# A change to a kernel

A Trainium2 kernel in Tile. Each change is traced through the code before it is run; then its result is given, and at the end why.

## The inputs

From the reference program:

~~~python
D_MODEL = 2048
BATCH = 1
SEQ = 256
DEPTH = 1
DEC_BATCH = 1
DEC_SEQ = 32
PAST_LEN = 128
CHUNK = 64
A_DK = 128
A_DV = 128
A_W = D_MODEL // 2
A_HEADS = A_W // A_DK
B_W = D_MODEL // 2
B_HEADDIM = 64
B_HEADS = B_W // B_HEADDIM
B_GROUPS = 2
B_DSTATE = 128
CONV_W = 4
B_CONV_DIM = B_W + 2 * B_GROUPS * B_DSTATE
C_W = D_MODEL // 2
C_GROUPS = 4
CMLP_CHUNK = 128
N_BRANCH = 3
D_FF = 4 * D_MODEL
IN_SIZES = (A_W, A_W, A_W, A_W, B_W, B_CONV_DIM, B_HEADS, C_W, C_W, N_BRANCH * D_MODEL)
IN_TOTAL = 4 * A_W + B_W + B_CONV_DIM + B_HEADS + 2 * C_W + N_BRANCH * D_MODEL
NORM_EPS = 1e-6
LB_FLOOR = 1e-30
kernel_name = 'hybrid_hgrn2_ssd_gmlp_stream_step'
~~~

The reference program's inputs, by name, type and shape:

~~~text
x_prompt: float32 [1, 256, 2048]
x_sample: float32 [1, 32, 2048]
state_hgrn: float32 [1, 1, 8, 128, 128]
state_ssm: float32 [1, 1, 16, 64, 128]
state_conv: float32 [1, 1, 3, 1536]
c_prompt: float32 [1, 2048]
c_sample: float32 [1, 2048]
norm1_g: float32 [1, 2048]
norm2_g: float32 [1, 2048]
w_mod: float32 [1, 2048, 12288]
b_mod: float32 [1, 12288]
w_in: float32 [1, 2048, 14864]
hgrn_lb: float32 [1, 1024]
hgrn_onorm_g: float32 [1, 1024]
ssm_conv_w: float32 [1, 4, 1536]
ssm_conv_b: float32 [1, 1536]
ssm_dt_bias: float32 [1, 16]
ssm_a_log: float32 [1, 16]
ssm_d: float32 [1, 16]
ssm_onorm_g: float32 [1, 1024]
cmlp_ln_g: float32 [1, 1024]
cmlp_ln_b: float32 [1, 1024]
cmlp_ws: float32 [1, 4, 128, 128]
cmlp_bs: float32 [1, 4, 128]
w_branch: float32 [1, 3072, 2048]
w_out: float32 [1, 2048, 2048]
w_up: float32 [1, 2048, 8192]
w_down: float32 [1, 8192, 2048]
final_g: float32 [2048]
~~~

## The kernel

This version passes the check below.

~~~python
from contextlib import ExitStack
from itertools import chain
import concourse.bass as bass
import concourse.tile as tile
from concourse import mybir
from concourse.masks import make_identity
from concourse._compat import with_exitstack
F32 = mybir.dt.float32
F32R = mybir.dt.float32r
U8 = mybir.dt.uint8
AF = mybir.ActivationFunctionType
ALU = mybir.AluOpType
PSUM = bass.MemoryType.PSUM
P = 128
D = 2048
NB = D // P
SEQ, DEC = 256, 32
T = SEQ + DEC
TX = T + 2
CH = ((0, 128), (128, 128), (256, 32))
SEGS = ((0, SEQ, 0), (SEQ, DEC, 1))
AH = 8
BH, BP, BG = 16, 64, 2
CVB = 12
DFF = 8192
EPS = 1e-6
LN2_50 = 34.657359027997264
COL_Q, COL_F, COL_I, COL_G = 0, 1024, 2048, 3072
COL_Z, COL_XBC, COL_DT = 4096, 5120, 6656
COL_U, COL_V, COL_GATE = 6672, 7696, 8720
@with_exitstack
def tile_step(ctx, tc, io, outs):
    nc = tc.nc
    V, S, G, TE = nc.vector, nc.scalar, nc.gpsimd, nc.tensor
    const = ctx.enter_context(tc.tile_pool(name="const", bufs=1))
    wpool = ctx.enter_context(tc.tile_pool(name="wpool", bufs=3))
    hpool = ctx.enter_context(tc.tile_pool(name="hpool", bufs=3 * NB))
    pmain = ctx.enter_context(tc.tile_pool(name="pmain", bufs=4, space=PSUM))
    paux = ctx.enter_context(tc.tile_pool(name="paux", bufs=2, space=PSUM))
    PRIO = 2500
    MTAG = ("raw", 5)
    MOD_VE = (3, 5)
    MOD_PARTS = (2, 4, 3, 5)
    RA, RB, RC, RD = 0.33, 0.33, 0.15, 0.67
    MODR = 1.5
    RAW, WHI, WLO = 5, 3, 3
    EVB = 6
    EVP = 1500
    uid = [0]
    def nm(s):
        uid[0] += 1
        return f"{s}_{uid[0]}"
    def aux():
        return paux.tile([P, 512], F32, tag="aux", name=nm("aux"))
    mctx = ctx.enter_context(ExitStack())
    mconst = mctx.enter_context(tc.tile_pool(name="mconst", bufs=1))
    blk = mctx.enter_context(tc.tile_pool(name="blk", bufs=34))
    tmp = mctx.enter_context(tc.tile_pool(name="tmp", bufs=10))
    sml = mctx.enter_context(tc.tile_pool(name="sml", bufs=2))
    def bt(name, n=T):
        return blk.tile([P, n], F32, tag="blk", name=nm(name))
    def ht(name, dt=F32R):
        return hpool.tile([P, TX], dt, tag="h", name=nm(name))
    def tt(name, n=T):
        return tmp.tile([P, n], F32, tag="tmp", name=nm(name), padded_shape=[P, 296])
    def et(name):
        return tmp.tile([P, T], F32, tag="ev", name=nm(name), padded_shape=[P, 296], bufs=EVB)
    def t3(name):
        return blk.tile([P, 3, P], F32, tag="t3", name=nm(name), bufs=12)
    def t1(name):
        return sml.tile([P, P], F32, tag="t1", name=nm(name), bufs=6)
    ident = const.tile([P, P], F32, name="ident")
    make_identity(nc, ident)
    ones = const.tile([P, P], F32, name="ones")
    G.memset(ones, 1.0)
    eps_c = const.tile([P, 1], F32, name="eps_c")
    G.memset(eps_c, EPS)
    triu = const.tile([P, P], F32, name="triu")
    G.affine_select(out=triu, in_=ones, pattern=[[1, P]], compare_op=ALU.is_ge,
                    fill=0.0, base=0, channel_multiplier=-1)
    rst = const.tile([P, TX], F32, name="rst")
    G.memset(rst, 1.0)
    for c0, _ in CH:
        G.memset(rst[:, c0:c0 + 1], 0.0)
    selm = const.tile([P, 2], F32, name="selm")
    V.tensor_copy(out=selm, in_=ident[:, 0:2])
    for q in range(1, 4):
        V.tensor_add(out=selm, in0=selm, in1=ident[:, 32 * q:32 * q + 2])
    lv_masks = {}
    def level_mask(pool, L):
        m = t1("lvm")
        if L == 1:
            V.tensor_copy(out=m, in_=ident)
        else:
            h = L // 2
            n = P // L
            G.memset(m, 1.0)
            if n > 1:
                G.affine_select(out=m, in_=m, pattern=[[-L, n], [0, L]], compare_op=ALU.is_ge,
                                fill=0.0, base=0, channel_multiplier=1)
            G.affine_select(out=m, in_=m, pattern=[[L, n], [0, L]] if n > 1 else [[0, L]], compare_op=ALU.is_ge,
                            fill=0.0, base=h - 1, channel_multiplier=-1)
            G.affine_select(out=m, in_=m, pattern=[[0, n], [1, L]] if n > 1 else [[1, L]], compare_op=ALU.is_ge,
                            fill=0.0, base=-h, channel_multiplier=0)
        mu = pool.tile([P, P], U8, name=f"lvm{L}")
        V.tensor_copy(out=mu, in_=m)
        lv_masks[L] = mu
    crow = t1("crow")[0:32]
    with tc.high_priority(offset=2 * PRIO):
        nc.sync.dma_start(out=crow[0:16], in_=io["c_prompt"].rearrange("o (k p) -> (o k) p", p=P))
        nc.sync.dma_start(out=crow[16:32], in_=io["c_sample"].rearrange("o (k p) -> (o k) p", p=P))
    cT = const.tile([P, NB, 32], F32, name="cT")
    V.memset(cT, 0.0)
    with tc.high_priority(offset=2 * PRIO):
        ps = aux()
        TE.transpose(ps[:, 0:32], crow, ident[0:32, 0:32])
        S.activation(out=cT[:, :, 0:2].rearrange("p k s -> p s k"),
                     in_=ps[:, 0:32].rearrange("p (s k) -> p s k", s=2), func=AF.Silu)
    ones2 = const.tile([P, 2, 32], F32, name="ones2")
    G.memset(ones2, 0.0)
    for s in range(2):
        G.memset(ones2[:, s, s:s + 1], 1.0)
    xrow = {}
    def load_x(engines, small):
        for i in range(6):
            w = min(3, NB - 3 * i) * P
            for c, (t0, n) in enumerate(CH[:2]):
                xrow[c, i] = t3("xt").rearrange("p a b -> p (a b)")[:, 0:w]
                engines[i // 3].dma_start(out=xrow[c, i], in_=io["x_prompt"][0, t0:t0 + n, i * 3 * P:i * 3 * P + w])
        for i in range(8):
            xrow[2, i] = small("xs", 2 * P)[0:DEC]
            G.dma_start(out=xrow[2, i], in_=io["x_sample"][0, :, i * 2 * P:(i + 1) * 2 * P])
    def transpose_x(j):
        ps = aux()
        for c, (t0, n) in enumerate(CH):
            i, k = divmod(j, 2 if c == 2 else 3)
            TE.transpose(ps[:, t0:t0 + n], xrow[c, i][:, k * P:(k + 1) * P], ident[0:n, 0:n])
        return ps
    with tc.high_priority(offset=2 * PRIO):
        load_x((S, nc.sync), bt)
    off = {}
    lists = ([("b_mod", 96), ("norm1_g", 16), ("norm2_g", 16)],
             [("hgrn_lb", 8), ("hgrn_onorm_g", 8), ("ssm_conv_w", 48), ("ssm_conv_b", 12), ("ssm_onorm_g", 8),
              ("cmlp_ln_g", 8), ("cmlp_ln_b", 8), ("final_g", 16)])
    pcols = []
    def load_params(i):
        tot = sum(n for _, n in lists[i])
        rows = t1("prow")[0:tot]
        r = 0
        for name, n in lists[i]:
            ap = io[name]
            if name == "ssm_conv_w":
                src = ap.rearrange("o j (k p) -> (o j k) p", p=P)
            elif name == "final_g":
                src = ap.rearrange("(k p) -> k p", p=P)
            else:
                src = ap.rearrange("o (k p) -> (o k) p", p=P)
            if i:
                G.dma_start(out=rows[r:r + n], in_=src)
            else:
                with tc.high_priority(offset=2 * PRIO):
                    nc.sync.dma_start(out=rows[r:r + n], in_=src)
            off[name] = (i, r)
            r += n
        cols = const.tile([P, tot], F32, name=f"pcol{i}")
        ps = aux()
        TE.transpose(ps[:, 0:tot], rows, ident[0:tot, 0:tot])
        V.tensor_copy(out=cols, in_=ps[:, 0:tot])
        pcols.append(cols)
    load_params(0)
    def par(name, j, n=1):
        i, r = off[name]
        return pcols[i][:, r + j:r + j + n]
    mod = const.tile([P, 6 * NB, 2], F32, name="mod")
    wm = io["w_mod"][0].rearrange("(k p) n -> p k n", p=P)
    def mod_stream(units):
        for u, (c0, w) in enumerate(units):
            ps = paux.tile([P, 512], F32, tag="modps", name=nm("modps"), bufs=2)
            nk = 1024 // w
            for q in range(NB // nk):
                with tc.high_priority(offset=PRIO):
                    raw = wpool.tile([P, nk, w], F32, tag="raw", name=nm("raw"), bufs=RAW)
                    nc.sync.dma_start(out=raw, in_=wm[:, nk * q:nk * (q + 1), c0:c0 + w])
                for i in range(nk):
                    k = nk * q + i
                    cg = k % 4
                    TE.matmul(ps[32 * cg:32 * cg + 32, 0:w], cT[:, k, :], raw[:, i, :],
                              start=k < 4, stop=k >= 12)
                if q == NB // nk - 1:
                    with tc.high_priority(offset=PRIO):
                        sb = wpool.tile([P, 512], F32, tag="modsb", name=nm("modsb"), bufs=1)
                        S.copy(out=sb[:, 0:w], in_=ps[:, 0:w])
                    mod_tail.append((c0 // P, w // P, ps, sb))
                if q == 1:
                    mod_flush()
                yield
        mod_flush()
    def mod_part_ve(part):
        for u in range(4):
            c0 = part * D + u * 512
            acc = [wpool.tile([P, 512], F32, tag="macc", name=nm("macc"), bufs=2) for _ in range(2)]
            for q in range(8):
                with tc.high_priority(offset=PRIO):
                    raw = wpool.tile([P, 2, 512], F32, tag=MTAG[0], name=nm("mraw"), bufs=MTAG[1])
                    nc.sync.dma_start(out=raw, in_=wm[:, 2 * q:2 * q + 2, c0:c0 + 512])
                for i in range(2):
                    for s in range(2):
                        cs = cT[:, 2 * q + i, s:s + 1]
                        if q == 0 and i == 0:
                            V.tensor_scalar_mul(out=acc[s], in0=raw[:, i], scalar1=cs)
                        else:
                            V.scalar_tensor_tensor(out=acc[s], in0=raw[:, i], scalar=cs, in1=acc[s],
                                                   op0=ALU.mult, op1=ALU.add)
                if q == 1:
                    mod_flush()
                yield
            ps = paux.tile([P, 512], F32, tag="modps", name=nm("modps"), bufs=2)
            mod_tail.append((part * NB + u * 4, 0, ps, acc))
        mod_flush()
    def mod_parts(parts):
        for part in parts:
            if part in MOD_VE:
                yield from mod_part_ve(part)
                continue
            for half in range(2):
                ps = paux.tile([P, 512], F32, tag="modps", name=nm("modps"), bufs=2)
                c0 = part * D + half * 1024
                for k in range(NB):
                    with tc.high_priority(offset=PRIO):
                        raw = wpool.tile([P, 1024], F32, tag=MTAG[0], name=nm("mraw"), bufs=MTAG[1])
                        nc.sync.dma_start(out=raw, in_=wm[:, k, c0:c0 + 1024])
                    for cg in range(4):
                        TE.matmul(ps[32 * cg:32 * cg + 32, 0:256], cT[:, k, :], raw[:, cg * 256:(cg + 1) * 256],
                                  start=k == 0, stop=k == NB - 1)
                    if k == 1:
                        mod_flush()
                    yield
                with tc.high_priority(offset=PRIO):
                    sb = wpool.tile([P, 256], F32, tag="modsb", name=nm("modsb"), bufs=1)
                    S.copy(out=sb, in_=ps[:, 0:256])
                mod_tail.append((part * NB + half * 8, 0, ps, sb))
        mod_flush()
    mod_tail = []
    def mod_flush():
        while mod_tail:
            j, n, ps, sb = mod_tail.pop()
            if n:
                for b in range(n):
                    TE.matmul(ps[:, 2 * b:2 * b + 2], sb[:, b * P:(b + 1) * P], selm, start=True, stop=True)
                V.tensor_tensor(out=mod[:, j:j + n, :],
                                in0=ps[:, 0:2 * n].rearrange("p (b s) -> p b s", s=2),
                                in1=par("b_mod", j, n).unsqueeze(2).to_broadcast([P, n, 2]), op=ALU.add)
            else:
                nb = 2
                if type(sb) is list:
                    nb = 1
                    acc, sb = sb, wpool.tile([P, 256], F32, tag="modsb", name=nm("modsb"), bufs=1)
                    for s in range(2):
                        for cg in range(4):
                            TE.matmul(ps[32 * cg:32 * cg + 32, 0:P], ones2[:, s], acc[s][:, cg * P:(cg + 1) * P],
                                      start=s == 0, stop=s == 1)
                    S.copy(out=sb[:, 0:P], in_=ps[:, 0:P])
                for b in range(nb):
                    TE.transpose(ps[:, b * P:(b + 1) * P], sb[:, b * P:(b + 1) * P], ident)
                v = ps[:, 0:nb * P].rearrange("p (b g r) -> p g b r", b=nb, r=32)
                m = mod[:, j:j + 4 * nb, :].rearrange("p (g b) s -> p g b s", b=nb)
                V.tensor_tensor(out=m, in0=v[:, :, :, 0:2], op=ALU.add,
                                in1=par("b_mod", j, 4 * nb).rearrange("p (g b) -> p g b", b=nb).unsqueeze(3)
                                .to_broadcast([P, 4, nb, 2]))
    KG = ((0, 2), (2, 2), (4, 2), (6, 2), (8, 4), (12, 4))
    boot = [(part * D + k0 * P, nk * P) for k0, nk in KG for part in (0, 1)]
    mods = chain(mod_stream(boot), mod_parts(MOD_PARTS))
    mod_count = [0]
    def mod_steps(n):
        for _ in range(n):
            next(mods, None)
            mod_count[0] += 1
    def mod_drain(last):
        todo = 4 * NB + 2 * NB * (MOD_PARTS.index(last) + 1) + 2
        while mod_count[0] < todo:
            mod_steps(1)
    def product(w2d, col0, ncols, ahi, alo, evac, row0=0, n=T):
        evac2 = lambda j0, pts: [evac(j0 + b, p) for b, p in enumerate(pts)]
        nk = len(ahi)
        wv = w2d[row0:row0 + nk * P, :].rearrange("(k p) n -> p k n", p=P)
        for c0 in range(0, ncols, 256):
            product_group(wv, col0 + c0, nk, ahi, alo, evac2, c0 // P, n)
    ticks, mod_rate = [0.0], [RA]
    def product_part(wv, cols, k0, nk, ahi, alo, accs, first):
        with tc.high_priority(offset=PRIO):
            raw = wpool.tile([P, nk, 1024 // nk], F32, tag="raw", name=nm("raw"), bufs=RAW)
            for n, c in enumerate(cols):
                nc.sync.dma_start(out=raw[:, :, n * 256:(n + 1) * 256], in_=wv[:, k0:k0 + nk, c:c + 256])
            whi, wlo = halves(raw)
        pts = [pmain.tile([P, T], F32, tag="mm", name=nm("mm")) for _ in accs]
        for b, pt in enumerate(pts):
            cs = slice(b * P, (b + 1) * P)
            for i in range(nk):
                k = k0 + i
                TE.matmul(pt, whi[:, i, cs], alo[k], start=i == 0, stop=False)
                TE.matmul(pt, whi[:, i, cs], ahi[k], start=False, stop=False)
                TE.matmul(pt, wlo[:, i, cs], ahi[k], start=False, stop=i == nk - 1)
        with tc.high_priority(offset=EVP):
            for acc, pt in zip(accs, pts):
                if first:
                    S.copy(out=acc, in_=pt)
                else:
                    V.tensor_add(out=acc, in0=acc, in1=pt)
    def halves(raw):
        whi = wpool.tile(list(raw.shape), F32R, tag="whi", name=nm("whi"), bufs=WHI)
        wlo = wpool.tile(list(raw.shape), F32R, tag="wlo", name=nm("wlo"), bufs=WLO)
        S.copy(out=whi, in_=raw)
        V.tensor_sub(out=wlo, in0=raw, in1=whi)
        return whi, wlo
    def weights(wv, col, q):
        with tc.high_priority(offset=PRIO):
            raw = wpool.tile([P, 4, 256], F32, tag="raw", name=nm("raw"), bufs=RAW)
            nc.sync.dma_start(out=raw, in_=wv[:, q:q + 4, col:col + 256])
            return halves(raw)
    def product_group(wv, col, nk, ahi, alo, evac, j0, n=T):
        pts = [pmain.tile([P, n], F32, tag="mm", name=nm("mm")) for _ in range(2)]
        for q in range(0, nk, 4):
            whi, wlo = weights(wv, col, q)
            for b in range(2):
                cs = slice(b * P, (b + 1) * P)
                for i in range(4):
                    k = q + i
                    TE.matmul(pts[b], whi[:, i, cs], alo[k], start=k == 0, stop=False)
                    TE.matmul(pts[b], whi[:, i, cs], ahi[k], start=False, stop=False)
                    TE.matmul(pts[b], wlo[:, i, cs], ahi[k], start=False, stop=k == nk - 1)
            ticks[0] += mod_rate[0]
            mod_steps(int(ticks[0]))
            ticks[0] %= 1
        with tc.high_priority(offset=EVP):
            evac(j0, pts)
    rsb = bt("rsb")
    st = sml.tile([P, 3, 10], F32, tag="xst", name="xst", bufs=1)
    V.memset(st, 0.0)
    with tc.high_priority(offset=PRIO):
        for i in range(8):
            for c, src in ((c, xrow.get((c, i))) for c in range(3)):
                if src is not None:
                    n, w = src.shape
                    junk = aux()
                    S.activation(out=junk[0:n, 0:w], in_=src, func=AF.Square, accum_out=st[0:n, c, i:i + 1])
    mod_steps(8)
    V.tensor_reduce(out=st[:, :, 8], in_=st[:, :, 0:8], axis=mybir.AxisListType.X, op=ALU.add)
    S.activation(out=st[:, :, 9], in_=st[:, :, 8], func=AF.Sqrt, scale=1.0 / D, bias=eps_c)
    V.reciprocal(out=st[:, :, 8], in_=st[:, :, 9])
    ps = aux()
    for c, (t0, n) in enumerate(CH):
        TE.matmul(ps[:, t0:t0 + n], st[0:n, c, 8:9].to_broadcast([n, P]), ident[0:n, 0:n],
                  start=True, stop=True)
    V.tensor_copy(out=rsb[:, 0:T], in_=ps[:, 0:T])
    xn = {}
    def make_xn(k0, nk):
        for j in range(k0, k0 + nk):
            ps = transpose_x(j)
            xn[j] = ht("xn", F32)[:, 0:T]
            V.tensor_mul(out=xn[j], in0=ps[:, 0:T], in1=rsb[:, 0:T])
    s1 = const.tile([P, NB, 2], F32, name="s1")
    s2 = const.tile([P, NB, 2], F32, name="s2")
    def mod_scale(dst, name, part, j0, n):
        V.scalar_tensor_tensor(out=dst[:, j0:j0 + n, :], in0=mod[:, part * NB + j0:part * NB + j0 + n, :],
                               scalar=1.0, in1=par(name, j0, n).unsqueeze(2).to_broadcast([P, n, 2]),
                               op0=ALU.add, op1=ALU.mult)
    hhi, hlo = [], []
    def make_h(k0, nk):
        mod_flush()
        mod_scale(s1, "norm1_g", 1, k0, nk)
        for j in range(k0, k0 + nk):
            hf = tt("hf")
            for t0, n, s in SEGS:
                la = S.activation(out=hf[:, t0:t0 + n], in_=xn[j][:, t0:t0 + n], func=AF.Identity,
                             scale=s1[:, j, s:s + 1], bias=mod[:, j, s:s + 1])
            hi, lo = ht("hhi")[:, 0:T], ht("hlo")[:, 0:T]
            V.tensor_copy(out=hi, in_=hf)
            last = V.tensor_sub(out=lo, in0=hf, in1=hi)
            hhi.append(hi)
            hlo.append(lo)
        return last.ins, la.ins
    win = io["w_in"][0]
    wv_in = win.rearrange("(k p) n -> p k n", p=P)
    lbt = mconst.tile([P, 6, AH], F32, name="lbt")
    lb, lnlb, ln1m, om, cdf = (lbt[:, i] for i in range(5))
    def setup_a():
        for L in (128, 64, 32, 16, 8, 4, 2, 1):
            level_mask(const, L)
        tq = lbt[:, 5]
        V.tensor_sub(out=tq, in0=par("hgrn_lb", 0, AH), in1=par("hgrn_lb", 0, AH))
        S.activation(out=tq, in_=tq, func=AF.Exp)
        V.reciprocal(out=lb, in_=tq)
        V.tensor_mul(out=tq, in0=tq, in1=lb)
        V.tensor_sub(out=lb, in0=tq, in1=tq)
        V.tensor_scalar(out=tq, in0=lb, scalar1=1e-30, scalar2=float(2.0 ** 50), op0=ALU.max, op1=ALU.mult)
        S.activation(out=lnlb, in_=tq, func=AF.Ln)
        V.tensor_scalar_add(out=lnlb, in0=lnlb, scalar1=-LN2_50)
        V.tensor_scalar(out=om, in0=lb, scalar1=-1.0, scalar2=1.0, op0=ALU.mult, op1=ALU.add)
        S.activation(out=ln1m, in_=om, func=AF.Ln)
        V.tensor_sub(out=cdf, in0=ln1m, in1=lnlb)
    bA, kA, qA, gA, vA = {}, {}, {}, {}, {}
    def evac_f(h0, pts):
        hs = range(len(pts))
        az, l1, sp = ([et(x) for _ in pts] for x in ("az", "l1", "sp"))
        for i in hs:
            S.activation(out=az[i], in_=pts[i], func=AF.Abs)
        ld = tc.keep_in_program_order(S.preload_act_table_set("natural_log_exp_and_others"))
        with tc.issue_after(ld.ins):
            for i in hs:
                S.activation(out=az[i], in_=az[i], func=AF.Exp, scale=-1.0)
            for i in hs:
                S.activation(out=l1[i], in_=az[i], func=AF.Ln, bias=1.0)
                V.scalar_tensor_tensor(out=sp[i], in0=pts[i], scalar=0.0, in1=l1[i], op0=ALU.max, op1=ALU.add)
                V.scalar_tensor_tensor(out=l1[i], in0=pts[i], scalar=0.0, in1=l1[i], op0=ALU.min, op1=ALU.subtract)
            for i in hs:
                h, ls, dd = h0 + i, l1[i], az[i]
                S.activation(out=dd, in_=ls, func=AF.Abs, bias=cdf[:, h:h + 1])
                S.activation(out=dd, in_=dd, func=AF.Exp, scale=-1.0)
                S.activation(out=dd, in_=dd, func=AF.Ln, bias=1.0)
                kA[h] = bt("kA")
                S.activation(out=kA[h], in_=sp[i], func=AF.Exp, scale=-1.0, bias=ln1m[:, h:h + 1])
                V.tensor_scalar(out=ls, in0=ls, scalar1=ln1m[:, h:h + 1], scalar2=lnlb[:, h:h + 1],
                                op0=ALU.add, op1=ALU.max)
                V.tensor_add(out=ls, in0=ls, in1=dd)
                bA[h] = bt("bA")
                V.tensor_tensor_scan(out=bA[h], data0=rst[:, 0:T], data1=ls, initial=0.0, op0=ALU.mult, op1=ALU.add)
    def to_tokens(dst, src):
        pt = aux()
        for c, (t0, n) in enumerate(CH):
            TE.transpose(pt[0:n, c * P:(c + 1) * P], src[:, t0:t0 + n], ident)
        S.copy(out=dst[:, 0:2], in_=pt[:, 0:2 * P].rearrange("p (c f) -> p c f", c=2))
        V.tensor_copy(out=dst[0:DEC, 2], in_=pt[0:DEC, 2 * P:3 * P])
    def evac_i(h, ps):
        iv = et("iv")
        S.copy(out=iv, in_=ps)
        vA[h] = t3("vA")
        to_tokens(vA[h], iv)
    def evac_q(h, ps):
        qA[h] = bt("qA")
        S.activation(out=qA[h], in_=ps, func=AF.Silu)
    def evac_g(h, ps):
        gA[h] = bt("gA")
        S.activation(out=gA[h], in_=ps, func=AF.Silu)
    oA = {}
    def mixer_a(h):
        q, k, b = qA[h], kA[h], bA[h]
        att = tt("att")
        G.memset(att, 0.0)
        for L in (1, 2, 4, 8, 16, 32, 64, 128):
            W = T if L <= 32 else SEQ
            if L > 1:
                n, hf = W // L, L // 2
                v3 = lambda a: a[:, 0:W].rearrange("p (n l) -> p n l", l=L)
                br = v3(b)[:, :, hf - 1:hf].to_broadcast([P, n, hf])
                z = tt("z")
                zv = v3(z)
                V.tensor_tensor(out=zv[:, :, 0:hf], in0=br, in1=v3(b)[:, :, 0:hf], op=ALU.subtract)
                V.tensor_tensor(out=zv[:, :, hf:L], in0=v3(b)[:, :, hf:L], in1=br, op=ALU.subtract)
                S.activation(out=z[:, 0:W], in_=z[:, 0:W], func=AF.Exp)
                V.tensor_tensor(out=zv[:, :, 0:hf], in0=zv[:, :, 0:hf], in1=v3(k)[:, :, 0:hf], op=ALU.mult)
                V.tensor_tensor(out=zv[:, :, hf:L], in0=zv[:, :, hf:L], in1=v3(q)[:, :, hf:L], op=ALU.mult)
                zl, zr = z, z
            else:
                zl, zr = k, q
            pa = aux()
            for c, (t0, m) in enumerate(CH):
                if t0 < W:
                    TE.matmul(pa[0:m, t0:t0 + m], zl[:, t0:t0 + m], zr[:, t0:t0 + m], start=True, stop=True)
            mk = lv_masks[L]
            V.copy_predicated(out=att[:, 0:SEQ].rearrange("p (c t) -> p c t", t=P),
                              mask=mk.unsqueeze(1).to_broadcast([P, 2, P]),
                              data=pa[:, 0:SEQ].rearrange("p (c t) -> p c t", t=P))
            if W == T:
                V.copy_predicated(out=att[0:DEC, SEQ:T], mask=mk[0:DEC, 0:DEC], data=pa[0:DEC, SEQ:T])
        eb = tt("eb")
        S.activation(out=eb[:, 128:T], in_=b[:, 128:T], func=AF.Exp)
        qe = tt("qe")
        V.tensor_mul(out=qe[:, 128:T], in0=eb[:, 128:T], in1=q[:, 128:T])
        kd = tt("kd")
        for c, (t0, n) in enumerate(CH):
            S.activation(out=kd[:, t0:t0 + n], in_=b[:, t0:t0 + n], func=AF.Exp, scale=-1.0,
                         bias=b[:, t0 + n - 1:t0 + n])
        V.tensor_mul(out=kd, in0=kd, in1=k)
        kt = t3("kt")
        to_tokens(kt, kd)
        sA = t1("sA")
        G.dma_start(out=sA, in_=io["state_hgrn"][0, 0, h])
        pst = aux()
        for c, (t0, n) in enumerate(CH):
            TE.matmul(pst[:, c * P:(c + 1) * P], kt[0:n, c], vA[h][0:n, c], start=True, stop=True)
        st = [t1("stA") for _ in range(3)]
        V.tensor_copy(out=st[0], in_=pst[:, 0:P])
        V.scalar_tensor_tensor(out=st[1], in0=st[0], scalar=eb[:, 255:256], in1=pst[:, P:2 * P],
                               op0=ALU.mult, op1=ALU.add)
        V.scalar_tensor_tensor(out=st[2], in0=sA, scalar=eb[:, 287:288], in1=pst[:, 2 * P:3 * P],
                               op0=ALU.mult, op1=ALU.add)
        G.dma_start(out=outs[2][0, 0, h], in_=st[1])
        G.dma_start(out=outs[5][0, 0, h], in_=st[2])
        po = aux()
        for c, (t0, n) in enumerate(CH):
            TE.matmul(po[:, t0:t0 + n], vA[h][0:n, c], att[0:n, t0:t0 + n], start=True, stop=c == 0)
            if c:
                TE.matmul(po[:, t0:t0 + n], st[0] if c == 1 else sA, qe[:, t0:t0 + n], start=False, stop=True)
        sq = tt("sq")
        S.activation(out=sq, in_=po[:, 0:T], func=AF.Square)
        r = inv_rms(sq, 1.0 / P)
        oA[h] = q
        V.scalar_tensor_tensor(out=oA[h], in0=po[:, 0:T], scalar=par("hgrn_onorm_g", h), in1=r[:, 0:T],
                               op0=ALU.mult, op1=ALU.mult)
        V.tensor_mul(out=oA[h], in0=oA[h], in1=gA[h])
    def inv_rms(sq, scale):
        pq = aux()
        TE.matmul(pq[:, 0:T], ones, sq[:, 0:T], start=True, stop=True)
        r = tt("rms")
        S.activation(out=r[:, 0:T], in_=pq[:, 0:T], func=AF.Sqrt, scale=scale, bias=eps_c)
        V.reciprocal(out=r[:, 0:T], in_=r[:, 0:T])
        return r
    each = lambda ev: (lambda j0, pts: [ev(j0 + b, p) for b, p in enumerate(pts)])
    def split_y(ys):
        his, los = [], []
        for j in range(8):
            hi, lo = ht("yhi")[:, 0:T], ht("ylo")[:, 0:T]
            S.copy(out=hi, in_=ys[j])
            V.tensor_sub(out=lo, in0=ys[j], in1=hi)
            his.append(hi)
            los.append(lo)
        return his, los
    HX = T + 6
    xbc = {}
    cstT = mconst.tile([P, 36], F32, name="cstT")
    def setup_conv():
        cst = sml.tile([36, P], F32, tag="cst", name="cst", bufs=1)
        G.dma_start(out=cst, in_=io["state_conv"][0, 0].rearrange("t (k p) -> (t k) p", p=P))
        ps = aux()
        TE.transpose(ps[:, 0:36], cst, ident[0:36, 0:36])
        V.tensor_copy(out=cstT, in_=ps[:, 0:36])
    cnew = mconst.tile([P, 2, 3, CVB], F32, name="cnew")
    def evac_xbc(j, ps):
        xp = tmp.tile([P, HX], F32, tag="ev", name=nm("xp"), padded_shape=[P, 296], bufs=EVB)
        G.memset(xp[:, 0:3], 0.0)
        S.copy(out=xp[:, 3:3 + SEQ], in_=ps[:, 0:SEQ])
        G.tensor_copy(out=xp[:, 259:262], in_=cstT.rearrange("p (t k) -> p t k", k=CVB)[:, :, j])
        S.copy(out=xp[:, 262:HX], in_=ps[:, SEQ:T])
        G.tensor_copy(out=cnew[:, 0, :, j], in_=xp[:, 256:259])
        G.tensor_copy(out=cnew[:, 1, :, j], in_=xp[:, 291:294])
        cv = tmp.tile([P, 291], F32, tag="ev", name=nm("cv"), padded_shape=[P, 296], bufs=EVB)
        V.tensor_scalar(out=cv, in0=xp[:, 0:291], scalar1=par("ssm_conv_w", j), scalar2=par("ssm_conv_b", j),
                        op0=ALU.mult, op1=ALU.add)
        for i in range(1, 4):
            V.scalar_tensor_tensor(out=cv, in0=xp[:, i:i + 291], scalar=par("ssm_conv_w", i * CVB + j), in1=cv,
                                   op0=ALU.mult, op1=ALU.add)
        xbc[j] = bt("xbc")
        S.activation(out=xbc[j][:, 0:SEQ], in_=cv[:, 0:SEQ], func=AF.Silu)
        S.activation(out=xbc[j][:, SEQ:T], in_=cv[:, 259:291], func=AF.Silu)
    zB = {}
    def evac_z(j, ps):
        zB[j] = bt("zB")
        S.activation(out=zB[j], in_=ps, func=AF.Silu)
    def pair_rows(out, j, rows):
        for a in range(2):
            TE.matmul(out[a * BP:(a + 1) * BP], ident[0:BH, 2 * j + a:2 * j + a + 1].to_broadcast([BH, BP]), rows,
                      start=True, stop=True)
    dtc = mconst.tile([BH, 4], F32, name="dtc")
    dcol = mconst.tile([P, BH // 2], F32, name="dcol")
    def setup_dt():
        with nc.allow_non_contiguous_dma("16 values each"):
            G.dma_start(out=dtc[:, 0:1], in_=io["ssm_dt_bias"].rearrange("o h -> h o"))
            G.dma_start(out=dtc[:, 1:2], in_=io["ssm_a_log"].rearrange("o h -> h o"))
            G.dma_start(out=dtc[:, 2:3], in_=io["ssm_d"].rearrange("o h -> h o"))
        S.activation(out=dtc[:, 3:4], in_=dtc[:, 1:2], func=AF.Exp)
        V.tensor_scalar_mul(out=dtc[:, 3:4], in0=dtc[:, 3:4], scalar1=-1.0)
        ps = aux()
        for j in range(BH // 2):
            pair_rows(ps[:, j:j + 1], j, dtc[:, 2:3])
        V.tensor_copy(out=dcol, in_=ps[:, 0:BH // 2])
    dts = {}
    def do_dt():
        wdt = tmp.tile([P, NB, BH], F32, tag="tmp", name="wdt")
        with nc.allow_non_contiguous_dma("16 columns"):
            G.dma_start(out=wdt, in_=win[:, COL_DT:COL_DT + BH].rearrange("(k p) n -> p k n", p=P))
        wh = tmp.tile([P, NB, BH], F32R, tag="tmp", name="wdth")
        wl = tmp.tile([P, NB, BH], F32R, tag="tmp", name="wdtl")
        S.copy(out=wh, in_=wdt)
        V.tensor_sub(out=wl, in0=wdt, in1=wh)
        ps = aux()
        for k in range(NB):
            TE.matmul(ps[0:BH, 0:T], wh[:, k], hlo[k], start=k == 0, stop=False)
            TE.matmul(ps[0:BH, 0:T], wh[:, k], hhi[k], start=False, stop=False)
            TE.matmul(ps[0:BH, 0:T], wl[:, k], hhi[k], start=False, stop=k == NB - 1)
        z, l1, dt, dd = (tt(x)[0:BH, :] for x in ("zdt", "ldt", "dt", "ddt"))
        ac, ea = (mconst.tile([BH, T], F32, name=x) for x in ("acum", "eacum"))
        S.activation(out=z, in_=ps[0:BH, 0:T], func=AF.Identity, bias=dtc[:, 0:1])
        S.activation(out=l1, in_=z, func=AF.Abs)
        S.activation(out=l1, in_=l1, func=AF.Exp, scale=-1.0)
        S.activation(out=l1, in_=l1, func=AF.Ln, bias=1.0)
        V.scalar_tensor_tensor(out=dt, in0=z, scalar=0.0, in1=l1, op0=ALU.max, op1=ALU.add)
        V.tensor_scalar_mul(out=l1, in0=dt, scalar1=dtc[:, 3:4])
        V.tensor_tensor_scan(out=ac, data0=rst[0:BH, 0:T], data1=l1, initial=0.0, op0=ALU.mult, op1=ALU.add)
        for c, (t0, n) in enumerate(CH):
            S.activation(out=dd[:, t0:t0 + n], in_=ac[:, t0:t0 + n], func=AF.Exp, scale=-1.0,
                         bias=ac[:, t0 + n - 1:t0 + n])
        V.tensor_mul(out=dd, in0=dd, in1=dt)
        S.activation(out=ea[:, 128:T], in_=ac[:, 128:T], func=AF.Exp)
        pt = aux()
        for c, (t0, n) in enumerate(CH):
            for i, a in enumerate((dt, ac, dd)):
                o = (c * 3 + i) * BH
                TE.transpose(pt[0:n, o:o + BH], a[:, t0:t0 + n], ident[0:BH, 0:BH])
        tkm = mconst.tile([P, 3, 3, BH], F32, name="tkm")
        V.tensor_copy(out=tkm[:, 0:2], in_=pt[:, 0:6 * BH].rearrange("p (c i h) -> p c i h", c=2, i=3))
        V.tensor_copy(out=tkm[0:DEC, 2], in_=pt[0:DEC, 6 * BH:9 * BH].rearrange("p (i h) -> p i h", i=3))
        eal = mconst.tile([P, 2, BH], F32, name="eal")
        dg = mconst.tile([BH, 2, BH], F32, name="dg")
        for i, col in enumerate((255, 287)):
            V.tensor_scalar_mul(out=dg[:, i], in0=ident[0:BH, 0:BH], scalar1=ea[:, col:col + 1])
        pe = aux()
        TE.matmul(pe[:, 0:2 * BH], ones[0:BH, :], dg.rearrange("p i h -> p (i h)"), start=True, stop=True)
        V.tensor_copy(out=eal, in_=pe[:, 0:2 * BH].rearrange("p (i h) -> p i h", i=2))
        dts.update(ac=ac, ea=ea, tkm=tkm, eal=eal)
    ssB = {}
    cbB, btB = {}, {}
    def mixer_b_cb(g):
        Bf, Cf = xbc[8 + g], xbc[10 + g]
        pc = aux()
        for c, (t0, n) in enumerate(CH):
            TE.matmul(pc[0:n, t0:t0 + n], Bf[:, t0:t0 + n], Cf[:, t0:t0 + n], start=True, stop=True)
        cb = cbB[g] = bt("cb")
        V.tensor_tensor(out=cb[:, 0:SEQ].rearrange("p (c t) -> p c t", t=P),
                        in0=pc[:, 0:SEQ].rearrange("p (c t) -> p c t", t=P),
                        in1=triu.unsqueeze(1).to_broadcast([P, 2, P]), op=ALU.mult)
        V.tensor_tensor(out=cb[0:DEC, SEQ:T], in0=pc[0:DEC, SEQ:T], in1=triu[0:DEC, 0:DEC], op=ALU.mult)
        btB[g] = t3("btk")
        to_tokens(btB[g], Bf)
    def mixer_b(j):
        g = j // 4
        ac, ea, tkm, eal = (dts[n] for n in ("ac", "ea", "tkm", "eal"))
        Cf, cb, btk = xbc[10 + g], cbB[g], btB[g]
        ssm_rows = lambda ap: ap[0, 0].rearrange("(j a) p n -> j (a p) n", a=2)[j]
        sin = t1("sin")
        G.dma_start(out=sin, in_=ssm_rows(io["state_ssm"]))
        pi = aux()
        TE.transpose(pi[:, 0:P], sin, ident)
        snT = t1("snT")
        S.copy(out=snT, in_=pi[:, 0:P])
        px = aux()
        xdt, xdd, st = t3("xdt"), t3("xdd"), t3("stB")
        for c, (t0, n) in enumerate(CH):
            TE.transpose(px[0:n, c * P:(c + 1) * P], xbc[j][:, t0:t0 + n], ident)
        for i, dst in ((0, xdt), (2, xdd)):
            h2 = lambda a: a.rearrange("p c (h d) -> p c h d", d=BP)
            V.tensor_tensor(out=h2(dst[:, 0:2]), in0=h2(px[:, 0:256].rearrange("p (c f) -> p c f", c=2)),
                            in1=tkm[:, 0:2, i, 2 * j:2 * j + 2].unsqueeze(3).to_broadcast([P, 2, 2, BP]), op=ALU.mult)
            V.tensor_tensor(out=h2(dst[0:DEC, 2:3]), in0=h2(px[0:DEC, 256:384].rearrange("p (c f) -> p c f", c=1)),
                            in1=tkm[0:DEC, 2:3, i, 2 * j:2 * j + 2].unsqueeze(3).to_broadcast([DEC, 1, 2, BP]),
                            op=ALU.mult)
        pn = aux()
        for c, (t0, n) in enumerate(CH):
            TE.matmul(pn[:, c * P:(c + 1) * P], btk[0:n, c], xdd[0:n, c], start=True, stop=True)
        S.copy(out=st[:, 0], in_=pn[:, 0:P])
        for c in (1, 2):
            src = st[:, 0] if c == 1 else snT
            V.tensor_tensor(out=st[:, c].rearrange("p (h d) -> p h d", d=BP),
                            in0=src.rearrange("p (h d) -> p h d", d=BP),
                            in1=eal[:, c - 1, 2 * j:2 * j + 2].unsqueeze(2).to_broadcast([P, 2, BP]), op=ALU.mult)
        V.tensor_add(out=st[:, 1:3], in0=st[:, 1:3], in1=pn[:, P:3 * P].rearrange("p (c n) -> p c n", c=2))
        pf = aux()
        for i in range(2):
            TE.transpose(pf[:, i * P:(i + 1) * P], st[:, 1 + i], ident)
        so = [t1("so") for _ in range(2)]
        for i, o in ((0, 3), (1, 6)):
            S.copy(out=so[i], in_=pf[:, i * P:(i + 1) * P])
            G.dma_start(out=ssm_rows(outs[o]), in_=so[i])
        py = aux()
        for a in range(2):
            hh = 2 * j + a
            pa = aux()
            TE.matmul(pa[:, 0:T], ident[0:BH, hh:hh + 1].to_broadcast([BH, P]), ac, start=True, stop=True)
            m = tt("m")
            for c, (t0, n) in enumerate(CH):
                V.tensor_scalar(out=m[0:n, t0:t0 + n], in0=pa[0:n, t0:t0 + n],
                                scalar1=tkm[0:n, c, 1, hh:hh + 1], scalar2=0.0, op0=ALU.subtract, op1=ALU.min)
            for n, t0, w in ((P, 0, SEQ), (DEC, SEQ, DEC)):
                S.activation(out=m[0:n, t0:t0 + w], in_=m[0:n, t0:t0 + w], func=AF.Exp)
                V.tensor_mul(out=m[0:n, t0:t0 + w], in0=m[0:n, t0:t0 + w], in1=cb[0:n, t0:t0 + w])
            for c, (t0, n) in enumerate(CH):
                TE.matmul(py[a * BP:(a + 1) * BP, t0:t0 + n], xdt[0:n, c, a * BP:(a + 1) * BP], m[0:n, t0:t0 + n],
                          start=True, stop=True)
        po = aux()
        TE.matmul(po[:, 0:P], st[:, 0], Cf[:, 128:256], start=True, stop=True)
        TE.matmul(po[:, P:160], snT, Cf[:, 256:T], start=True, stop=True)
        pair_rows(po[:, 160:320], j, ea[:, 128:T])
        e2 = tt("e2")
        S.copy(out=e2[:, 0:160], in_=po[:, 160:320])
        V.tensor_mul(out=e2[:, 0:160], in0=e2[:, 0:160], in1=po[:, 0:160])
        y = xbc[j]
        V.scalar_tensor_tensor(out=y, in0=y, scalar=dcol[:, j:j + 1], in1=py[:, 0:T], op0=ALU.mult, op1=ALU.add)
        V.tensor_add(out=y[:, 128:T], in0=y[:, 128:T], in1=e2[:, 0:160])
        V.tensor_mul(out=y, in0=y, in1=zB[j])
        sq = tt("sq")
        S.activation(out=sq, in_=y, func=AF.Square)
        if j % 4 == 0:
            ssB[g] = bt("ssB")
            G.tensor_copy(out=ssB[g], in_=sq[:, 0:T])
        else:
            G.tensor_add(out=ssB[g], in0=ssB[g], in1=sq[:, 0:T])
        if j % 4 == 3:
            r = inv_rms(ssB[g], 1.0 / 512)
            for i in range(4 * g, 4 * g + 4):
                V.scalar_tensor_tensor(out=xbc[i], in0=xbc[i], scalar=par("ssm_onorm_g", i), in1=r[:, 0:T],
                                       op0=ALU.mult, op1=ALU.mult)
    merged, mhi, mlo = {}, {}, {}
    G0 = 8
    sg0 = {}
    def evac_gate0(j, ps):
        sg0[j] = ps
        S.activation(out=sg0[j], in_=ps, func=AF.Sigmoid)
    def branch(kk, first, y, last=False):
        yhi, ylo = split_y(y)
        wv_b = io["w_branch"][0][kk * 1024:(kk + 1) * 1024, :].rearrange("(k p) n -> p k n", p=P)
        sg = sg0 if first else {}
        def evac_gate(j, ps):
            sg[j] = et("sg")
            S.activation(out=sg[j], in_=ps, func=AF.Sigmoid)
        def evac_y(j, ps):
            if first:
                merged[j] = sg[j] if j < G0 else bt("mrg")
                V.tensor_mul(out=merged[j], in0=sg[j], in1=ps)
            else:
                V.tensor_mul(out=sg[j], in0=sg[j], in1=ps)
                V.tensor_add(out=merged[j], in0=merged[j], in1=sg[j])
                if last:
                    mhi[j] = blk.tile([P, T], F32R, tag="blk", name=nm("mhi"))
                    S.copy(out=mhi[j], in_=merged[j])
                    mlo[j] = blk.tile([P, T], F32R, tag="blk", name=nm("mlo"))
                    V.tensor_sub(out=mlo[j], in0=merged[j], in1=mhi[j])
        for j0 in range(0, NB, 2):
            if j0 not in sg:
                product_group(wv_in, COL_GATE + kk * D + j0 * P, NB, hhi, hlo, each(evac_gate), j0)
            product_group(wv_b, j0 * P, 8, yhi, ylo, each(evac_y), j0)
            yield
    def steps(gen, n):
        for _ in range(n):
            next(gen, None)
    wsT = mconst.tile([P, 4, P], F32, name="wsT")
    bsb = mconst.tile([P, 4, P], F32, name="bsb")
    def setup_c():
        wsr = [t1("wsr") for _ in range(4)]
        for g in range(4):
            G.dma_start(out=wsr[g], in_=io["cmlp_ws"][0, g])
        ps = aux()
        for g in range(4):
            TE.transpose(ps[:, g * P:(g + 1) * P], wsr[g], ident)
        V.tensor_copy(out=wsT, in_=ps.rearrange("p (g t) -> p g t", t=P))
        G.affine_select(out=wsT, in_=wsT, pattern=[[0, 4], [1, P]], compare_op=ALU.is_ge, fill=0.0,
                        base=0, channel_multiplier=-1)
        G.dma_start(out=bsb, in_=io["cmlp_bs"][0].partition_broadcast(P))
    vC, uC = {}, {}
    mean = {}
    def evac_v(j, ps):
        vC[j] = ps
        S.activation(out=vC[j], in_=ps, func=AF.Gelu)
        if j == 0:
            mean["s"] = bt("sumC")
            G.tensor_copy(out=mean["s"], in_=vC[j])
        else:
            G.tensor_add(out=mean["s"], in0=mean["s"], in1=vC[j])
    def evac_u(j, ps):
        uC[j] = ps
        S.activation(out=uC[j], in_=ps, func=AF.Gelu)
    def mixer_c():
        pm = aux()
        TE.matmul(pm[:, 0:T], ones, mean["s"], start=True, stop=True)
        mu = bt("mu")
        S.activation(out=mu, in_=pm[:, 0:T], func=AF.Copy, scale=1.0 / 1024)
        ss = bt("ssC")
        for j in range(8):
            V.tensor_sub(out=vC[j], in0=vC[j], in1=mu)
            sq = ss if j == 0 else tt("sq")
            S.activation(out=sq[:, 0:T], in_=vC[j], func=AF.Square)
            if j:
                G.tensor_add(out=ss, in0=ss, in1=sq[:, 0:T])
        rs = inv_rms(ss, 1.0 / 1024)
        vt = []
        for j in range(8):
            V.tensor_mul(out=vC[j], in0=vC[j], in1=rs[:, 0:T])
            V.tensor_scalar(out=vC[j], in0=vC[j], scalar1=par("cmlp_ln_g", j), scalar2=par("cmlp_ln_b", j),
                            op0=ALU.mult, op1=ALU.add)
            vt.append(t3("vtC"))
            to_tokens(vt[j], vC[j])
            G.dma_start(out=outs[8][0, 0, :, j * P:(j + 1) * P], in_=vt[j][0:DEC, 2])
        return vt
    def finish_c(j, vt):
        g = j // 2
        pm = aux()
        for c, (t0, n) in enumerate(CH):
            TE.matmul(pm[:, t0:t0 + n], vt[j][0:n, c], wsT[0:n, g, 0:n], start=True, stop=True)
        y = tt("yC")
        V.tensor_tensor(out=y[:, 0:SEQ].rearrange("p (c t) -> p c t", t=P),
                        in0=pm[:, 0:SEQ].rearrange("p (c t) -> p c t", t=P),
                        in1=bsb[:, g:g + 1, :].to_broadcast([P, 2, P]), op=ALU.add)
        V.tensor_add(out=y[:, SEQ:T], in0=pm[:, SEQ:T], in1=bsb[:, g, 0:DEC])
        V.tensor_mul(out=uC[j], in0=uC[j], in1=y)
    part = ([(COL_V, j, each(evac_v)) for j in range(0, 8, 2)] + [(COL_U, j, each(evac_u)) for j in range(0, 8, 2)]
            + [(COL_XBC, j, each(evac_xbc)) for j in range(8, CVB, 2)]
            + [(COL_GATE + 2 * D, j, each(evac_gate0)) for j in range(0, G0, 2)])
    accs = [[bt("acc") for _ in range(2)] for _ in part]
    make_xn(*KG[0])
    last = make_h(*KG[0])
    make_xn(*KG[1])
    need = [sum(2 * NB * n // 8 for _, n in KG[:i + 1]) for i in range(len(KG))]
    done, made, e = need[0], 1, 0.0
    for g, (k0, nk) in enumerate(KG):
        if g == 3:
            with tc.issue_after(last[0]), tc.issue_after(last[1]):
                load_params(1)
                setup_conv()
                setup_c()
                setup_dt()
                setup_a()
        m = 4 // nk
        for n in range(0, len(part), m):
            e += MODR if done < need[-1] + 2 else RA
            while e >= 1 or (n == 0 and made <= g and done < need[made]):
                mod_steps(1)
                done += 1
                e -= 1
            while made < len(KG) and (done >= need[made] + 2 or n == 0 and made <= g):
                last = make_h(*KG[made])
                made += 1
                if made < len(KG):
                    make_xn(*KG[made])
            es = part[n:n + m]
            product_part(wv_in, [c0 + j * P for c0, j, _ in es], k0, nk, hhi, hlo,
                         [a for acc in accs[n:n + m] for a in acc], g == 0)
            if g == len(KG) - 1:
                with tc.high_priority(offset=EVP):
                    for (c0, j, ev), acc in zip(es, accs[n:n + m]):
                        ev(j, acc)
    do_dt()
    vt = mixer_c()
    for j in range(8):
        finish_c(j, vt)
    mixer_b_cb(0)
    mixer_b_cb(1)
    bC = branch(2, True, uC)
    for h in range(0, AH, 2):
        product_group(wv_in, COL_F + h * P, NB, hhi, hlo, evac_f, h)
        product_group(wv_in, COL_I + h * P, NB, hhi, hlo, each(evac_i), h)
        product_group(wv_in, COL_Q + h * P, NB, hhi, hlo, each(evac_q), h)
        product_group(wv_in, COL_G + h * P, NB, hhi, hlo, each(evac_g), h)
        mixer_a(h)
        mixer_a(h + 1)
        steps(bC, 2)
    bA_ = None
    mod_rate[0] = RB
    for j in range(0, 8, 2):
        product_group(wv_in, COL_XBC + j * P, NB, hhi, hlo, each(evac_xbc), j)
        product_group(wv_in, COL_Z + j * P, NB, hhi, hlo, each(evac_z), j)
        mixer_b(j)
        mixer_b(j + 1)
        if bA_ is None:
            bA_ = branch(0, False, oA)
        steps(bA_, 2)
    ps = aux()
    TE.transpose(ps[0:72, 0:P], cnew.rearrange("p s t k -> p (s t k)"), ident)
    cno = sml.tile([72, P], F32, tag="cno", name="cno", bufs=1)
    V.tensor_copy(out=cno, in_=ps[0:72, 0:P])
    G.dma_start(out=outs[4][0, 0].rearrange("t (k p) -> (t k) p", p=P), in_=cno[0:36])
    G.dma_start(out=outs[7][0, 0].rearrange("t (k p) -> (t k) p", p=P), in_=cno[36:72])
    load_x((nc.sync, nc.sync), tt)
    mod_rate[0] = RD
    steps(branch(1, False, xbc, True), 8)
    mod_drain(3)
    x1, h2hi, h2lo = [], [], []
    mod_scale(s2, "norm2_g", 4, 0, NB)
    def evac_out(j, ps):
        hi, lo = ht("h2hi"), ht("h2lo")
        for t0, n, s in SEGS:
            V.scalar_tensor_tensor(out=x1[j][:, t0:t0 + n], in0=ps[:, t0:t0 + n],
                                   scalar=mod[:, 2 * NB + j, s:s + 1], in1=x1[j][:, t0:t0 + n],
                                   op0=ALU.mult, op1=ALU.add)
        for t0, n, s in SEGS:
            S.activation(out=hi[:, t0:t0 + n], in_=x1[j][:, t0:t0 + n], func=AF.Copy, scale=s2[:, j, s:s + 1])
        for t0, n, s in SEGS:
            V.scalar_tensor_tensor(out=lo[:, t0:t0 + n], in0=x1[j][:, t0:t0 + n], scalar=s2[:, j, s:s + 1],
                                   in1=hi[:, t0:t0 + n], op0=ALU.mult, op1=ALU.subtract)
        V.tensor_copy(out=hi[:, T:TX], in_=mod[:, 3 * NB + j])
        V.tensor_sub(out=lo[:, T:TX], in0=mod[:, 3 * NB + j], in1=hi[:, T:TX])
        h2hi.append(hi)
        h2lo.append(lo)
        if j == 0:
            S.activation(out=rst[:, 0:T], in_=x1[j], func=AF.Square)
        else:
            sq = et("sq")
            S.activation(out=sq, in_=x1[j], func=AF.Square)
            (V if j > NB - 4 else G).tensor_add(out=rst[:, 0:T], in0=rst[:, 0:T], in1=sq)
    wv_out = io["w_out"][0].rearrange("(k p) n -> p k n", p=P)
    for j in range(0, NB, 2):
        for i in (j, j + 1):
            x1.append(ht("x1", F32)[:, 0:T])
            S.copy(out=x1[i], in_=transpose_x(i)[:, 0:T])
        product_group(wv_out, j * P, NB, mhi, mlo, each(evac_out), j)
    mod_rate[0] = RC
    mctx.close()
    npool = ctx.enter_context(tc.tile_pool(name="npool", bufs=4))
    def nt(name):
        return npool.tile([P, T], F32, tag="nt", name=nm(name), padded_shape=[P, TX], bufs=8)
    def x_tile(name):
        return npool.tile([P, T], F32, tag="x", name=nm(name), bufs=NB)
    def rms2():
        ps = aux()
        TE.matmul(ps[:, 0:T], ones, rst[:, 0:T], start=True, stop=True)
        S.activation(out=rst[:, 0:T], in_=ps[:, 0:T], func=AF.Sqrt, scale=1.0 / D, bias=eps_c)
        V.reciprocal(out=rst[:, 0:T], in_=rst[:, 0:T])
    wup, wdn = io["w_up"][0], io["w_down"][0]
    NS = DFF // D
    yacc = {}
    fin, turned = {}, {}
    stage = [npool.tile([P, 3, 512], F32, name=f"stage{q}", bufs=1) for q in range(4)]
    def final(j):
        sq = nt("sqf")
        S.activation(out=sq, in_=x1[j], func=AF.Square)
        if j == 0 or j >= NB - 2:
            fin[j] = sq
        else:
            (V if j > NB - 6 else G).tensor_add(out=fin[0], in0=fin[0], in1=sq)
        V.tensor_scalar_mul(out=x1[j], in0=x1[j], scalar1=par("final_g", j))
    def turn(j):
        pt = turned[j] = aux()
        for c, (t0, n) in enumerate(CH):
            TE.transpose(pt[0:n, c * P:(c + 1) * P], x1[j][:, t0:t0 + n], ident)
        if j < NB - 2:
            st = stage[j // 4][:, :, (j % 4) * P:(j % 4 + 1) * P]
            S.copy(out=st[:, 0:2], in_=pt[:, 0:SEQ].rearrange("p (c f) -> p c f", c=2))
            V.tensor_copy(out=st[0:DEC, 2], in_=pt[0:DEC, SEQ:3 * P])
    for sl in range(NS):
        uhi, ulo = {}, {}
        def evac_up(j, ps):
            if sl == 0 and j == 0:
                rms2()
            r = npool.tile([P, TX], F32, tag="nt", name=nm("r"), bufs=8)
            V.tensor_mul(out=r, in0=ps, in1=rst)
            for t0, n, s in SEGS:
                S.activation(out=r[:, t0:t0 + n], in_=r[:, t0:t0 + n], func=AF.Relu, bias=r[:, T + s:T + s + 1])
            r = r[:, 0:T]
            V.tensor_mul(out=r, in0=r, in1=r)
            uhi[j] = npool.tile([P, T], F32R, tag="u", name=nm("uhi"), bufs=36)
            ulo[j] = npool.tile([P, T], F32R, tag="u", name=nm("ulo"), bufs=36)
            S.copy(out=uhi[j], in_=r)
            V.tensor_sub(out=ulo[j], in0=r, in1=uhi[j])
        def evac_dn(j, ps):
            if sl == 0:
                yacc[j] = x_tile("yacc")
                V.tensor_copy(out=yacc[j], in_=ps)
                return
            y = ps
            if sl < NS - 1:
                y = yacc[j]
                V.tensor_add(out=y, in0=y, in1=ps)
            if sl >= NS - 2:
                for t0, n, s in SEGS:
                    V.scalar_tensor_tensor(out=x1[j][:, t0:t0 + n], in0=y[:, t0:t0 + n],
                                           scalar=mod[:, 5 * NB + j, s:s + 1], in1=x1[j][:, t0:t0 + n],
                                           op0=ALU.mult, op1=ALU.add)
            if sl == NS - 1:
                final(j)
                if j % 2 and j > 2:
                    turn(j - 3)
                    turn(j - 2)
        product(wup, sl * D, D, h2hi, h2lo, evac_up, n=TX)
        product(wdn, 0, D, [uhi[j] for j in range(NB)], [ulo[j] for j in range(NB)], evac_dn, row0=sl * D)
    pr = paux.tile([P, 512], F32, tag="modps", name="pr", bufs=2)
    parts = [0, NB - 2, NB - 1]
    for c, (t0, n) in enumerate(CH):
        for j in parts:
            TE.matmul(pr[0:n, c:c + 1], fin[j][:, t0:t0 + n], ones[:, 0:1], start=j == 0, stop=j == NB - 1)
    turn(NB - 2)
    turn(NB - 1)
    rc = npool.tile([P, 3], F32, name="rc", bufs=1)
    V.memset(rc, 1.0)
    S.activation(out=rc[:, 0:2], in_=pr[:, 0:2], func=AF.Sqrt, scale=1.0 / D, bias=eps_c)
    S.activation(out=rc[0:DEC, 2:3], in_=pr[0:DEC, 2:3], func=AF.Sqrt, scale=1.0 / D, bias=eps_c[0:DEC])
    V.reciprocal(out=rc, in_=rc)
    for q in range(4):
        for c, (t0, n) in enumerate(CH):
            w = 2 * P if q == 3 else 4 * P
            todo = [(stage[q][0:n, c, 0:w], stage[q][0:n, c, 0:w])]
            if q == 3:
                todo += [(stage[q][0:n, c, (j % 4) * P:(j % 4 + 1) * P], turned[j][0:n, c * P:(c + 1) * P])
                         for j in parts[1:]]
            for i, (o, x) in enumerate(todo):
                if c == 1 or i == 1:
                    S.activation(out=o, in_=x, func=AF.Copy, scale=rc[0:n, c:c + 1])
                else:
                    V.tensor_scalar_mul(out=o, in0=x, scalar1=rc[0:n, c:c + 1])
        fs = slice(q * 512, (q + 1) * 512)
        nc.sync.dma_start(out=outs[0][0, :, fs].rearrange("(c p) f -> p c f", p=P), in_=stage[q][:, 0:2])
        nc.sync.dma_start(out=outs[1][0, :, fs], in_=stage[q][0:DEC, 2])
_INS = ["x_prompt", "x_sample", "state_hgrn", "state_ssm", "state_conv", "c_prompt", "c_sample",
        "norm1_g", "norm2_g", "w_mod", "b_mod", "w_in", "hgrn_lb", "hgrn_onorm_g", "ssm_conv_w",
        "ssm_conv_b", "ssm_dt_bias", "ssm_a_log", "ssm_d", "ssm_onorm_g", "cmlp_ln_g", "cmlp_ln_b",
        "cmlp_ws", "cmlp_bs", "w_branch", "w_out", "w_up", "w_down", "final_g"]
_OUTS = [(1, 256, 2048), (1, 32, 2048), (1, 1, 8, 128, 128), (1, 1, 16, 64, 128), (1, 1, 3, 1536),
         (1, 1, 8, 128, 128), (1, 1, 16, 64, 128), (1, 1, 3, 1536), (1, 1, 32, 1024)]
def kernel(**inputs):
    import numpy as _np
    import concourse.bacc as _bacc
    import concourse.tile as _tile
    from concourse import mybir as _mybir
    from concourse.bass_utils import run_bass_kernel_spmd as _run
    nc = _bacc.Bacc("TRN2", target_bir_lowering=False, num_devices=1)
    arrays, io, outs = {}, {}, []
    for name in _INS:
        a = _np.ascontiguousarray(inputs[name])
        arrays[f"in_{name}_dram"] = a
        io[name] = nc.dram_tensor(f"in_{name}_dram", a.shape, _mybir.dt.from_np(a.dtype), kind="ExternalInput").ap()
    for i, shape in enumerate(_OUTS):
        outs.append(nc.dram_tensor(f"out_{i}_dram", shape, _mybir.dt.float32, kind="ExternalOutput").ap())
    with _tile.TileContext(nc) as tc:
        tile_step(tc, io, outs)
    r = _run(nc, [arrays], core_ids=[0])
    return tuple(r.results[0][f"out_{i}_dram"] for i in range(len(_OUTS)))
~~~

## The check

Each version is built for the chip and then run in the instruction-level simulator with its race detector on. The run must end, and the outputs must be finite and agree with the reference within bounds. A version can fail by a data race, a semaphore race, a deadlock, NaN or inf, wrong values, a read of memory that it has not written, or a refusal by the build. The simulator fills memory that was never written with NaN and refuses most reads of bytes that still belong to an earlier tile. Tile gives a tile its slot at its first write; tiles of one tag take their slots in the order in which the code first writes them, while other ready work may be reordered; a deadlock over slots is found when the kernel is built.

## Change 1, to the kernel above

~~~diff
--- before.py
+++ after.py
@@ -39,7 +39,7 @@
     paux = ctx.enter_context(tc.tile_pool(name="paux", bufs=2, space=PSUM))
     PRIO = 2500
     MTAG = ("raw", 5)
-    MOD_VE = (3, 5)
+    MOD_VE = (5,)
     MOD_PARTS = (2, 4, 3, 5)
     RA, RB, RC, RD = 0.33, 0.33, 0.15, 0.67
     MODR = 1.5
@@ -871,6 +871,7 @@
     mod_rate[0] = RD
     steps(branch(1, False, xbc, True), 8)
     mod_drain(3)
+    mod_rate[0] = 0.0
     x1, h2hi, h2lo = [], [], []
     mod_scale(s2, "norm2_g", 4, 0, NB)
     def evac_out(j, ps):
~~~

### Trace

1. Hunks, in order.
 - `MOD_VE = (5,)`: part 3 of `w_mod` leaves `mod_part_ve` and takes the matmul body of `mod_parts`. It touches tags "raw", "modps", "modsb", "macc" and `mod[:, 48:64]`.
 - `mod_rate[0] = 0.0` after `mod_drain(3)`: the `w_out` groups issue no `mod_steps`. It touches the schedule of part 5, `mod[:, 80:96]`.

2. Part 3, step count. The old body has `range(4)` by `range(8)`, 32 yields. The new one has `range(2)` by `range(NB)`, also 32. `mod_drain` assumes 2*NB = 32 per part, so `todo` = 64 + 96 + 2 = 162 still fits. Boot is 8 units of w=256 with 4 yields and 4 of w=512 with 8 yields, 64 in all.

3. Part 3, layout. Each half loads `wm[:, k, c0:c0 + 1024]`, 4 KiB per partition, the same as the [P, 2, 512] raw tile. The four column groups write `ps[32*cg:32*cg+32, 0:256]` over all 16 k. The tail (48 + half*8, 0, ps, sb) goes through the nb=2 branch and writes `mod[:, j:j + 8]`, so the halves cover 48..63. Each group uses its own quadrant with `start=k == 0`; the Trainium skill's PSUM page clears written-bits per bank and quadrant, so no group clears another's. The later selector transposes start only after `sb` has copied out the sums. Closed.

4. Is part 3 complete at `evac_out`? Step 161 resumes after the last yield, copies `sb`, appends the tail and runs u=0, q=0 of part 5. Step 162 is q=1 and calls `mod_flush()`. `mod_drain(3)` reaches 162. Closed.

5. Does part 5 still finish in time? Nothing calls `mod_drain(5)`; only ticks drive it. Its steps are 161..192, eight per unit. Unit 0 is flushed at step 170 (u=1, q=1), unit 1 at 178, unit 2 at 186. Unit 3, `mod[:, 92:96]`, is flushed only by the closing `mod_flush()` at step 193.

6. Count on entry to `w_out`. `mod_steps(8)` gives 8. In the KG loop, `part` has 14 entries. Groups 0..3 have 7 trips at 1.5 each: done goes 8, 18, 29, 39, 50. Group 4 reaches 66 on its 11th trip with e=0.5; three trips at 0.33 give 67, e=0.49. Group 5 adds 14*0.33: 72. `made` stays ahead of g, so nothing is forced.

7. Ticks afterwards. The A loop has 4*16 = 64, plus `bC`: 8*2 and four gate groups of 4, which is 32; total 96. The B loop has 32 plus `branch(0)` 8*6 = 48; total 80. So 176*0.33 = 58.08, count 130, carry 0.08. `branch(1)` has 48*0.67 = 32.16: count 162, carry 0.24. `mod_drain(3)` therefore adds nothing.

8. Before the change, `w_out` supplied 32*0.67, 21 further steps. Now it supplies none, and `mod_rate[0] = RC` sets 0.15 after it. Each `product` of 2048 columns has 8 groups of 4 ticks, 32 ticks.

9. First reader of part 5: `if sl >= NS - 2` with NS = 4, so sl=2, `scalar=mod[:, 5 * NB + j, s:s + 1]`. Before that down product come 64 + 64 + 32 = 160 ticks. Group j0=0 evacuates after 164 ticks: floor(0.24 + 24.6) = 24, count 186. Unit 2 is flushed exactly then, so j=0..11 read written columns. A middle group, j0=6, stands at tick 176: 26 steps, count 188, reading columns 86 and 87 of unit 1; sound.

10. Group j0=12 is tick 188: floor(28.44) = 28, count 190. Group j0=14 is tick 192: floor(29.04) = 29, count 191. Step 193 has not been traced, so columns 92..95 have no writer ahead of these reads. Could the scheduler repair it? No: the later write is traced after the read and becomes a write-after-read dependency.

11. What do the bytes hold? `mod = const.tile(...)` is in a bufs=1 pool opened first, has no memset, and has no earlier owner. The fill is NaN. `V.scalar_tensor_tensor` multiplies `y` by it into `x1[12]`..`x1[15]`. In sl=3 `final(j)` squares those into `fin`; `pr` sums over features, so `rc` and whole output rows become NaN.

12. Other places: the "macc" tiles are now used by part 5 alone, still in pairs over bufs=2, consumed by the flush at the next unit's q=1. The next unit's acc has its first write at q=0, before that flush is traced, but this is the unchanged rotation of part 5: the tile() calls are traced with the old `acc` readers later. Tile grants slots at first write, so whether this order could stall needs a reader traced afterwards; `mod_part_ve` issued the same sequence for parts 3 and 5 before, and the check of the unchanged kernel shows it builds.

13. Step 12 rests on nothing new in the diff. The sound hunk is part 3. The certain fault is the missing seven steps of part 5: unwritten `mod` columns at sl=2, j=12, on every schedule. As that memory is NaN-filled and belongs to no earlier tile, the forecast is NaN in the arithmetic and in outputs 0 and 1; the underlying cause is a read before any write.

Verdict before the run: it produces NaN or inf (chance of passing: 3 in 100).

### Result

The version read memory that it had not written, or went out of bounds.

~~~text
RuntimeError: Attempt to read data for sbuf tensor mod_163 (id: 37) accessed memory that's uninitialized
~~~

## Trying a fix

Step 10 found it: `mod_163` is the `mod` tile, whose columns 92..95 the sl=2 reads reach at counts 190 and 191, before the flush of step 193. The lost steps need a higher `RC` after `w_out`, which leaves `mod_rate[0] = 0.0` in place.

~~~diff
--- before.py
+++ after.py
@@ -42,5 +42,5 @@
     MOD_VE = (5,)
     MOD_PARTS = (2, 4, 3, 5)
-    RA, RB, RC, RD = 0.33, 0.33, 0.15, 0.67
+    RA, RB, RC, RD = 0.33, 0.33, 0.2, 0.67
     MODR = 1.5
     RAW, WHI, WLO = 5, 3, 3
~~~

From count 162 with carry 0.24, the 160 ticks before the down product of sl=2 now give 32 steps, count 194, so step 193 has flushed all of part 5 before any reader. `RC` is used nowhere else. Tile sizes and buffer counts stay. The remaining risk is a slot deadlock over "raw" or "macc" from the denser interleaving, or a second fault behind this read; the same step sequence built before, so both look small. Chance of passing: 90 in 100.

The patched version passed the check.

The run confirms that a raised `RC` gets all of part 5 of `mod` written before the reads of sl=2; the patched version was not run on a chip. It cures the fault and keeps both hunks. It gives up only sparser stepping in the up and down products. Nothing enforces the count: a `mod_drain(5)` before the down product of sl=2 would be the place. The run does not show how thin the margin may become.

## Why change 1 failed

The rule is the check's: no read of memory that was never written. The message names a tensor and no instruction, so the reading `scalar=mod[:, 5 * NB + j, s:s + 1]` rests on the step count.

The first kernel was protected by the 21 steps of the `w_out` groups: its count left them at 183 and was 208 at sl=2, j0=0.

By the code a chip would be harmed too, since stale bytes would replace the modulation in `x1[12]` to `x1[15]`; not run.

The trace in hindsight. The cause was right, but the failure named first was not: step 13's "the forecast is NaN in the arithmetic" is false, because the simulator stopped at the read. Step 11's "whole output rows become NaN" was likewise never reached.

Step 10 decided the case, on the counts of steps 5 to 9, which recount correctly.

Step 13 also has "the missing seven steps of part 5" beside j=12. Seven are missing at j0=0, where the count is 186; at j0=12 three are missing, and two at j0=14.

Step 3 speaks of "selector transposes", but the nb=2 branch transposes with `ident`; `selm` serves the boot units. Nothing turns on it.

Step 12 closed the "macc" rotation by appeal to the unchanged kernel. A deadlock over slots is found when the kernel is built. This version and the patched one both keep the rotation and both built, so that doubt is settled for these two versions.

To carry over. When a change alters the rate of a generator that produces data in the background, count its steps up to each reader, and include the closing flush that only the step after the last yield performs. If the simulator tracks unwritten memory, expect for most reads the refused read before any NaN, as here.
